# Two-layer transformer with differential attention, pooling and routed experts

A Trainium2 kernel in raw Bass, and a series of changes to it. Each change is traced through the code, then its result is given.

The kernel runs one instruction stream per engine and orders the streams, and dependent steps within a stream, by counted semaphores. Modulation, projections and sixteen attention units come first, with vector and scalar work alternating between two sets of small `stat` columns. Each expert layer then walks 32 experts in groups of three: `choose` builds selection matrices, `gather` and `spread` fill `xsT`, and `gate_up`, `transposes`, `down` and `combine` accumulate the result in banks 0 to 3. Expert weights rotate through three slots of `ring`. Experts with more than 64 tokens get further turns in a runtime loop of up to `OVER` = 7.

## The inputs

The reference program's inputs, by name, type and shape:

~~~text
x: float32 [1, 256, 1024]
c: float32 [1, 1024]
ctx: float32 [1, 256, 1024]
c_ctx: float32 [1024]
ada_w: float32 [2, 1024, 6144]
ada_b: float32 [2, 6144]
norm1_g: float32 [2, 1024]
norm2_g: float32 [2, 1024]
attn_w_in: float32 [1, 1024, 3072]
attn_w_out: float32 [1, 1024, 1024]
attn_q_gain: float32 [1, 64]
attn_k_gain: float32 [1, 64]
attn_lq1: float32 [1, 64]
attn_lk1: float32 [1, 64]
attn_lq2: float32 [1, 64]
attn_lk2: float32 [1, 64]
attn_sub_gain: float32 [1, 128]
pool_w_in: float32 [1, 1024, 1024]
pool_w_group: float32 [1, 4, 256, 256]
pool_scale: float32 [1, 1024]
pool_w_out: float32 [1, 1024, 1024]
router_w: float32 [1024, 32]
router_b: float32 [32]
moe_w_gate: float32 [2, 32, 1024, 512]
moe_w_up: float32 [2, 32, 1024, 512]
moe_w_down: float32 [2, 32, 512, 1024]
~~~

## The kernel

This version passes the check below. Parts that the changes do not touch are left out, as marked.

~~~python
import math
from contextlib import ExitStack
import numpy as np
import concourse.bass as bass
from concourse import mybir
F32 = mybir.dt.float32
BF16 = mybir.dt.bfloat16
I32 = mybir.dt.int32
ALU = mybir.AluOpType
ACT = mybir.ActivationFunctionType
AX = mybir.AxisListType.X
P = 128
D = 1024
KC = D // P
SEQ = 256
NT = SEQ // P
HEADS, HD = 8, 64
EPS = 1e-6
LAM_INIT = 0.8 - 0.6 * math.exp(-0.3 * 0)
SCALE = HD ** -0.5
NE, NG, PER_G = 32, 4, 8
FF = 512
SLOTS = 64
OVER = (2 * SEQ) // (SLOTS + 1)
GRP = 3
BODY = 2 * GRP
TURNS = NE // BODY
GW = GRP * SLOTS
WINDOWS = (2, 4, 8, 16)
PAD = max(WINDOWS) // 2
UP = SEQ + 2 * PAD
C_ID, C_TRI, C_ONES, C_SEL = 0, 128, 256, 384
C_IOTA = 512
C_STACK = C_IOTA + GW
C_W4 = C_STACK + 32
C_W32 = C_W4 + 4
C_BASE = C_W32 + 32
C_DELTA = C_BASE + 32
C_TILE = C_DELTA + 32
N_CONST = C_TILE + 8
V_C, V_N1, V_N2, V_PS, V_SUB, V_ADA = 0, 16, 32, 48, 56, 57
N_VEC = V_ADA + 64
R_QG, R_KG, R_LQ, R_RB = 0, 64, 128, 384
N_ROW = 416
COL_PARTS = (0, 1, 3, 4)
# ... lines 46 to 70 left out
def program(nc, x_d, ctx_d, ada_w, ada_b, w_in, w_out, pool_in, pool_grp, pool_out, router_w,
            w_gate, w_up, w_down, vec_d, row_d, const_d, rope_d, inv_n_d, out_d):
    stack = ExitStack()
    with stack:
        def sb(name, n, dt=F32):
            return stack.enter_context(nc.sbuf_tensor(name, [P, n], dt))
        def sem(name):
            return stack.enter_context(nc.semaphore(name))
        ring = sb("ring", 36864)
        X = sb("X", 2048)
        HT = sb("HT", 4096)
        KT = sb("KT", 4096)
        QT = sb("QT", 2048)
        TMP = sb("TMP", 2048)
# ... lines 85 to 92 left out
        PS = stack.enter_context(nc.psum_tensor("PS", [P, 8, 512], F32))
        def bank(i, n=1):
            return PS[:, i, :] if n == 1 else PS[:, i:i + n, :].rearrange("p b n -> p (b n)")
# ... lines 96 to 100 left out
        def unit(i):
            return ring[:, 8192 * i:8192 * (i + 1)].rearrange("p (k n) -> p k n", k=8)
# ... lines 103 to 147 left out
        def rt(i, n=64):
            return TMP[:, 64 * i:64 * i + n]
        def t2(ap):
            return ap.rearrange("p (t e) -> p t e", t=NT)
# ... lines 152 to 165 left out
        def ust(b, i, n=1):
            return stat[:, 50 + 10 * b + i:50 + 10 * b + i + n]
        def oss(b):
            return stat[:, 70 + b:71 + b]
        def oms(b):
            return stat[:, 72 + b:73 + b]
        def col(l, what):
            c = 32 * l + 8 * what
            return cols[:, c:c + 8]
        def bias_col(i):
            l, p = divmod(i, 6)
            c = V_ADA + 8 * (4 * l + COL_PARTS.index(p))
            return vec[:, c:c + 8]
# ... lines 179 to 192 left out
        pin_in, pout_in, invn_in, u_done, up_ready, d_ready, y1_done, y1_ready, po_done = (
            sem(n) for n in ("pin_in", "pout_in", "invn_in", "u_done", "up_ready", "d_ready", "y1_done", "y1_ready", "po_done"))
        out_stored, borders = sem("out_stored"), sem("borders")
        class Layer:
            def __init__(self, l):
                self.l = l
                self.gu_in = [sem(f"gu_in{l}_{i}") for i in range(3)]
                self.dn_in = [sem(f"dn_in{l}_{i}") for i in range(3)]
                (self.shifted, self.parts, self.sg_done, self.s_ready, self.xg_done, self.xs_done, self.gu_done,
                 self.silu_done, self.h_ready, self.tr_done, self.t_ready, self.dn_done, self.y_ready, self.acc_done) = (
                    sem(f"{n}{l}") for n in ("shifted", "parts", "sg_done", "s_ready", "xg_done", "xs_done", "gu_done",
                                             "silu_done", "h_ready", "tr_done", "t_ready", "dn_done", "y_ready", "acc_done"))
                (self.ov_in, self.ov_shift, self.ov_parts, self.ov_sg, self.ov_s, self.ov_xg, self.ov_xs, self.ov_gu,
                 self.ov_silu, self.ov_h, self.ov_tr, self.ov_t, self.ov_y) = (
                    sem(f"ov_{n}{l}") for n in ("in", "shift", "parts", "sg", "s", "xg", "xs", "gu", "silu", "h", "tr", "t", "y"))
            def slot(self, e):
                return (e + self.l) % 3
        layers = [Layer(0), Layer(1)]
        ov_slot = [L.slot(NE - 1) for L in layers]
        block = stack.enter_context(nc.Block())
        @block.sync
        def _(sp):
            def rows_of(w, c0, n):
                return w.rearrange("(k p) n -> p k n", p=P)[:, :, c0:c0 + n]
            def load_expert(L, e, s):
                sp.dma_start(gu_w[s][:, :, 0, :], w_gate[L.l, e].rearrange("(k p) f -> p k f", p=P)).then_inc(L.gu_in[s], 16)
                sp.dma_start(gu_w[s][:, :, 1, :], w_up[L.l, e].rearrange("(k p) f -> p k f", p=P)).then_inc(L.gu_in[s], 16)
                sp.dma_start(dn_w[s], w_down[L.l, e].rearrange("(c p) n -> p c n", p=P)).then_inc(L.dn_in[s], 16)
            def load_freed(L, e, s):
                sp.wait_ge(L.gu_done, e - 2)
                sp.wait_ge(L.dn_done, e - 2)
                load_expert(L, e, s)
            sp.dma_start(vec[:, :], vec_d).then_inc(vec_in, 16)
            sp.dma_start(ctx_sb, ctx_d[0].rearrange("(t p) d -> p t d", p=P)).then_inc(ctx_in, 16)
            sp.dma_start(x_sb, x_d[0].rearrange("(t p) d -> p t d", p=P)).then_inc(x_in, 16)
            def load_ada(i):
                sp.dma_start(unit(i % 2), rows_of(ada_w[i // 6], D * (i % 6), D)).then_inc(ada_in[i], 16)
# ... lines 230 to 249 left out
            L = layers[0]
            sp.wait_ge(mod_mm, 12)
            load_expert(L, 0, 0)
            sp.wait_ge(oT_ready, 16)
            sp.wait_ge(mod_used, 12)
            load_expert(L, 2, 2)
            sp.wait_ge(op_done, 4)
            load_expert(L, 1, 1)
            for L in layers:
# ... lines 259 to 263 left out
                if L.l == 0:
                    sp.wait_ge(L.gu_done, 30)
                    sp.wait_ge(L.dn_done, 30)
                    sp.dma_start(pool_w, rows_of(pool_in[0], 0, D)).then_inc(pin_in, 16)
                    sp.dma_start(grp_w, pool_grp[0].rearrange("g (i p) n -> p g i n", p=P)).then_inc(pin_in, 16)
                    sp.wait_ge(L.gu_done, 31)
                    sp.wait_ge(L.dn_done, 31)
                    sp.dma_start(pout_w, rows_of(pool_out[0], 0, D)).then_inc(pout_in, 16)
                sp.wait_ge(L.gu_done, NE)
                sp.wait_ge(L.dn_done, NE)
                sp.wait_ge(routed, L.l + 1)
                n_ov = sp.value_load(ov_info[0:1, OVER:OVER + 1], min_val=0, max_val=OVER)
                with sp.Fori(0, OVER) as i:
                    with sp.If(i < n_ov):
                        sp.wait_ge(L.dn_done, NE + i)
                        e = sp.value_load(ov_info[0:1, bass.ds(i, 1)], min_val=0, max_val=NE - 1)
                        s = ov_slot[L.l]
                        sp.dma_start(gu_w[s][:, :, 0, :], w_gate[L.l, bass.ds(e, 1)].rearrange("o (k p) f -> p (o k) f", p=P)).then_inc(L.ov_in, 16)
                        sp.dma_start(gu_w[s][:, :, 1, :], w_up[L.l, bass.ds(e, 1)].rearrange("o (k p) f -> p (o k) f", p=P)).then_inc(L.ov_in, 16)
                        sp.dma_start(dn_w[s], w_down[L.l, bass.ds(e, 1)].rearrange("o (c p) n -> p (o c) n", p=P)).then_inc(L.ov_in, 16)
                if L.l == 0:
                    L1 = layers[1]
                    sp.wait_ge(L.acc_done, 1)
                    load_expert(L1, 0, L1.slot(0))
# ... lines 288 to 296 left out
            def inverse_root(n, ap):
                pool.wait_ge(ms_ready, n + 1)
                nc.gpsimd.tensor_tensor(ap, ap, mhalf[:, 0:ap.shape[1]], ALU.pow).then_inc(pow_done, 1)
# ... lines 300 to 308 left out
        def _(pe):
            mm, tr = nc.tensor.matmul, nc.tensor.transpose
            def ada_mm(i):
# ... lines 312 to 314 left out
                else:
                    pe.wait_ge(mod_used, i)
                for c in range(2):
                    for half in range(2):
# ... lines 319 to 323 left out
            def ada_fin(i):
                pe.wait_ge(mod_raw, i + 1)
                if i % 6 in COL_PARTS:
                    for k in range(KC):
                        ins = tr(PS[:, k // 4, 128 * (k % 4):128 * (k % 4) + 128], modraw[:, P * k:P * k + P], ident)
                else:
                    for half in range(2):
                        ins = mm(bank(half), sel, modraw[:, 512 * half:512 * half + 512], start=True, stop=True)
                ins.then_inc(mod_fin, 1)
# ... lines 333 to 349 left out
            def proj(n):
                which, t, u = ("k", n, 2) if n < 4 else ("v", n - 4, 0) if n < 8 else ("q", n - 8, 1)
                pe.wait_ge(w_in_s[which], 16)
                if n >= 2:
                    pe.wait_ge(proj_used, n - 1)
                for half in range(2):
                    for k in range(KC):
                        ins = mm(bank(4 + 2 * (n % 2) + half), hT[:, k, P * t:P * t + P],
                                 unit(u)[:, k, 512 * half:512 * half + 512], start=k == 0, stop=k == KC - 1)
                ins.then_inc(proj_done, 1)
            def kq_transpose(m):
                pe.wait_ge(qn_ready, m + 1)
                if m >= 1:
                    pe.wait_ge(kq_in, m)
                for h in range(HEADS):
                    ins = tr(PS[:, 2 + h // 4, P * (h % 4):P * (h % 4) + P], qn[:, P * h:P * h + P], ident)
                ins.then_inc(kq_tr, 1)
# ... lines 367 to 377 left out
            for u in range(18):
# ... lines 379 to 386 left out
                if 1 <= u <= 16:
                    v = u - 1
                    pe.wait_ge(w_ready, v + 1)
                    if v >= 1:
                        pe.wait_ge(wT_ready, v)
# ... lines 392 to 399 left out
                if u >= 2:
                    v = u - 2
                    pe.wait_ge(on_ready, v + 1)
                    tr(PS[:, 3, 128:256], o_n[:, v % 2, :], ident).then_inc(o_tr, 1)
                if 1 <= u <= 16:
                    v = u - 1
# ... lines 406 to 419 left out
            def norm_transpose(n):
                pe.wait_ge(xn_ready, 2 * n + 2)
                for k in range(KC):
                    if k >= 4:
                        pe.wait_ge((h2_v, h2_a)[k % 2], 4 * n + (k - 4) // 2 + 1)
                    for t in range(NT):
                        ins = tr(PS[:, 4 + k % 4, P * t:P * t + P], xn[:, t, P * k:P * k + P], ident)
                    ins.then_inc(nt_tr, 1)
                pe.wait_ge(h2_v, 4 * n + 4)
                pe.wait_ge(h2_a, 4 * n + 4)
# ... lines 430 to 448 left out
            def accumulate_zero(start):
                z = ccols[:, :].bitcast(BF16)
                for b in range(4):
                    ins = mm(bank(b), z[:, 0:128], z[:, :], start=start, stop=not start, skip_group_check=True)
                return ins
            def gather(k0, n, dst):
                for c in range(2):
                    for t in range(NT):
                        ins = mm(PS[:, dst, GW * c:GW * c + n], xn[:, t, P * (k0 + c):P * (k0 + c) + P], s01[:, t, 0:n],
                                 start=t == 0, stop=t == NT - 1)
                return ins
            def gate_up(s, xs, j, ks):
                for k in ks:
                    for f in range(2):
                        ins = mm(PS[64 * f:64 * f + 64, 4, :], xs[:, k, SLOTS * j:SLOTS * j + SLOTS],
                                 gu_w[s][:, k, :, 256 * f:256 * f + 256], start=k == 0, stop=k == KC - 1)
                return ins
            def transposes(g, j):
                for t in range(NT):
                    tr(PS[:, 5, P * t:P * t + P], g[:, t, j].rearrange("p a n -> p (a n)"), ident)
                for c in range(2):
                    ins = tr(PS[:, 5, 256 + P * c:256 + P * c + P], h_sb[:, P * c:P * c + P], ident)
                return ins
            def down(s):
                for c in range(4):
                    a, b = divmod(c, 2)
                    lhs = t_sb[:, 256 + P * b + 64 * a:256 + P * b + 64 * a + 64]
                    for f in range(2):
                        ins = mm(PS[64 * f:64 * f + 64, 6, :], lhs, dn_w[s][:, c, 512 * f:512 * f + 512],
                                 start=c == 0, stop=c == 3)
                return ins
            def combine():
                for t in range(NT):
                    for f in range(2):
                        r = slice(64 * f, 64 * f + 64)
                        ins = mm(bank(2 * t + f), t_sb[r, P * t:P * t + P], y_sb[r, :], start=False, stop=False,
                                 skip_group_check=True)
                return ins
            def experts(L):
                pe.wait_ge(L.s_ready, 1)
                for r in range(4):
                    if r >= 2:
                        pe.wait_ge(L.xs_done, r - 1)
                    gather(2 * r, GW, 7 - r % 2).then_inc(L.xg_done, 1)
                pe.wait_ge(routed, L.l + 1)
                accumulate_zero(True)
# ... lines 495 to 497 left out
                def step(e, c, it, last=False):
                    j, n = c % GRP, c + 1
                    pe.wait_ge(L.h_ready, e + 1)
                    transposes(sg[c // GRP % 2], j).then_inc(L.tr_done, 1)
                    if not last:
                        pe.wait_ge(L.gu_in[L.slot(n)], (2 * it + n // 3) * 32 + 32)
# ... lines 504 to 507 left out
                    pe.wait_ge(L.dn_in[L.slot(c)], (2 * it + c // 3) * 16 + 16)
                    down(L.slot(c)).then_inc(L.dn_done, 1)
                    more = not last and c < BODY and j < 2 and not isinstance(it, int)
                    if more:
                        if j == 0:
                            pe.wait_ge(L.s_ready, 2 * it + c // 3 + 2)
                        pe.wait_ge(L.xs_done, (2 * it + c // 3) * 4 + 4 + 2 * j)
                        gather(4 * j, GW, 7).then_inc(L.xg_done, 1)
                    if not last:
                        gate_up(L.slot(n), xsT[n // GRP % 2], n % GRP, range(4, KC)).then_inc(L.gu_done, 1)
                    pe.wait_ge(L.y_ready, e + 1)
                    combine()
                    if more:
                        pe.wait_ge(L.xs_done, (2 * it + c // 3) * 4 + 5 + 2 * j)
                        gather(4 * j + 2, GW, 7).then_inc(L.xg_done, 1)
                with pe.Fori(0, TURNS) as it:
                    for c in range(BODY):
                        step(BODY * it + c, c, it)
                step(BODY * TURNS, 0, TURNS)
                step(BODY * TURNS + 1, 1, TURNS, last=True)
                n_ov = pe.value_load(ov_info[0:1, OVER:OVER + 1], min_val=0, max_val=OVER)
                s = ov_slot[L.l]
                with pe.Fori(0, OVER) as i:
                    with pe.If(i < n_ov):
                        pe.wait_ge(L.ov_s, i + 1)
                        for r in range(4):
                            if r:
                                pe.wait_ge(L.ov_xs, 4 * i + r)
                            gather(2 * r, SLOTS, 7).then_inc(L.ov_xg, 1)
                        pe.wait_ge(L.ov_xs, 4 * i + 4)
                        pe.wait_ge(L.ov_in, 48 * i + 48)
                        gate_up(s, xsT[1], 0, range(KC)).then_inc(L.ov_gu, 1)
                        pe.wait_ge(L.ov_h, i + 1)
                        transposes(sg[1], 0).then_inc(L.ov_tr, 1)
                        pe.wait_ge(L.ov_t, i + 1)
                        down(s).then_inc(L.dn_done, 1)
                        pe.wait_ge(L.ov_y, i + 1)
                        combine()
                accumulate_zero(False).then_inc(L.acc_done, 1)
            norm_transpose(0)
            route_products(layers[0])
            experts(layers[0])
            norm_transpose(1)
            pe.wait_ge(pin_in, 32)
            for b in range(8):
# ... lines 553 to 580 left out
        def _(act):
            A = nc.scalar.activation
            act.dma_start(const[:, :], const_d).then_inc(const_in, 16)
            act.dma_start(rows, row_d[0].partition_broadcast(P)).then_inc(rows_in, 16)
            act.dma_start(rope_raw, rope_d.rearrange("p (a t d) -> p a t d", a=2, t=NT)).then_inc(rows_in, 16)
            act.wait_ge(vec_in, 16)
            act.wait_ge(zeroed, 1)
            A(ccols[:, :].rearrange("p (k m) -> p m k", m=32)[:, 0:2, :],
              vec[:, V_C:V_C + 16].rearrange("p (m k) -> p m k", m=2), ACT.Silu).then_inc(silu_c, 1)
            act.wait_ge(ctx_in, 16)
            for t in range(NT):
                if t:
                    act.wait_ge(ss_ready, t)
                A(sq, ctx_sb[:, t, :], ACT.Square, accum_out=ss0[:, t:t + 1]).then_inc(ss_ready, 1)
            act.wait_ge(x_in, 16)
            for t in range(NT):
                act.wait_ge(ss_ready, 2 + t)
                A(sq, x_sb[:, t, :], ACT.Square, accum_out=ss0[:, 2 + t:3 + t]).then_inc(ss_ready, 1)
            def mod_copy(i):
                act.wait_ge(mod_mm, i + 1)
                if i >= 1:
                    act.wait_ge(mod_fin, i)
                nc.scalar.copy(modraw, bank(0, 2)).then_inc(mod_raw, 1)
            mod_copy(0)
            mod_copy(1)
            act.wait_ge(lam_sum, 1)
            A(lam_s, lam_s, ACT.Exp).then_inc(lam_exp, 1)
            act.wait_ge(mod_used, 2)
            for k in range(KC):
                act.wait_ge(xt_c, k + 1)
# ... lines 611 to 614 left out
            def kq_copy(m):
                act.wait_ge(kq_tr, m + 1)
                dst = kT[:, :, P * m:P * m + P] if m < 4 else qT[:, :, P * (m - 4):P * (m - 4) + P]
                nc.scalar.copy(dst, bank(2, 2).rearrange("p (h t) -> p h t", h=HEADS)).then_inc(kq_in, 1)
            for n in range(10):
# ... lines 620 to 623 left out
                else:
                    m = n if n < 4 else n - 4
                    if m >= 1:
                        act.wait_ge(qn_ready, m)
                    nc.scalar.copy(raw, src).then_inc(proj_used, 1)
                    act.wait_ge(proj_used, n + 1)
# ... lines 630 to 639 left out
            for u in range(17):
                if u < 16:
                    b = u % 2
                    act.wait_ge(max_ready, u + 1)
                    if u >= 2:
                        act.wait_ge(w_ready, u - 1)
                    for m in range(2):
                        ins = A(probs[:, b, m, :], bank(4 + 2 * b + m), ACT.Exp, bias=ust(b, 2 + m),
# ... lines 648 to 658 left out
                if u >= 1:
                    act.wait_ge(pv_done, v + 1)
                    if v >= 2:
                        act.wait_ge(on_ready, v - 1)
                    nc.scalar.copy(o_sb[:, b, :], PS[:, 3, 0:128]).then_inc(o_ready, 1)
                    act.wait_ge(o_ready, 2 * v + 1)
                    A(o_junk, o_sb[:, b, :], ACT.Square, accum_out=oss(b)).then_inc(o_ready, 1)
            act.wait_ge(scored, 16)
            act.dma_start(rw, router_w.rearrange("(k p) e -> p k e", p=P)).then_inc(rw_in, 16)
            act.wait_ge(mod_used, 12)
            def norm_part(n, l, what):
                for t in range(NT):
                    act.wait_ge(x_upd, 4 * n + 2 * t + 2)
                    if n or t:
                        act.wait_ge(ssn_ready, 2 * n + t)
                    A(bank(0, 2), x_sb[:, t, :], ACT.Square, accum_out=ssn[:, t:t + 1]).then_inc(ssn_ready, 1)
                for k in range(1, KC, 2):
                    act.wait_ge(nt_tr, 8 * n + k + 1)
                    A(h2T[:, k, :], PS[:, 4 + k % 4, 0:256], ACT.Identity, bias=col(l, what + 1)[:, k:k + 1],
                      scale=col(l, what)[:, k:k + 1]).then_inc(h2_a, 1)
            def route_part(L):
                act.wait_ge(rt_part, L.l + 1)
                nc.scalar.copy(part_lg, PS[:, 0, 0:256]).then_inc(rt_sb, 1)
                act.wait_ge(lg_ready, L.l + 1)
                A(rt(0), rt(0), ACT.Exp).then_inc(lg_exp, 1)
            def spread(L, xs, k0, n, src):
                for c in range(2):
                    k = k0 + c
                    ins = A(xs[:, k, 0:n], PS[:, src, GW * c:GW * c + n], ACT.Identity,
                            bias=col(L.l, 3)[:, k:k + 1], scale=col(L.l, 2)[:, k:k + 1])
                return ins
            def experts(L):
                for r in range(4):
                    act.wait_ge(L.xg_done, r + 1)
                    spread(L, xsT[0], 2 * r, GW, 7 - r % 2).then_inc(L.xs_done, 1)
                act.wait_ge(L.gu_done, 1)
                A(silu_sb, PS[:, 4, 0:256], ACT.Silu).then_inc(L.silu_done, 1)
                def step(e, c, it, last=False):
# ... lines 697 to 700 left out
                    if more:
                        act.wait_ge(L.xg_done, (2 * it + c // 3) * 4 + 5 + 2 * j)
                        spread(L, xsT[(c // 3 + 1) % 2], 4 * j, GW, 7).then_inc(L.xs_done, 1)
                    if not last:
                        act.wait_ge(L.gu_done, e + 2)
                        act.wait_ge(L.h_ready, e + 1)
                        A(silu_sb, PS[:, 4, 0:256], ACT.Silu).then_inc(L.silu_done, 1)
                    if more:
                        act.wait_ge(L.xg_done, (2 * it + c // 3) * 4 + 6 + 2 * j)
                        spread(L, xsT[(c // 3 + 1) % 2], 4 * j + 2, GW, 7).then_inc(L.xs_done, 1)
                with act.Fori(0, TURNS) as it:
                    for c in range(BODY):
# ... lines 713 to 717 left out
                with act.Fori(0, OVER) as i:
                    with act.If(i < n_ov):
                        for r in range(4):
                            act.wait_ge(L.ov_xg, 4 * i + r + 1)
                            spread(L, xsT[1], 2 * r, SLOTS, 7).then_inc(L.ov_xs, 1)
                        act.wait_ge(L.ov_gu, i + 1)
                        A(silu_sb, PS[:, 4, 0:256], ACT.Silu).then_inc(L.ov_silu, 1)
                        act.wait_ge(L.ov_tr, i + 1)
                        nc.scalar.copy(t_sb, bank(5)).then_inc(L.ov_t, 1)
            norm_part(0, 0, 2)
            route_part(layers[0])
# ... lines 729 to 743 left out
            for t in range(NT):
                act.wait_ge(x_upd, 12 + 2 * t + 2)
                act.dma_start(out_d[0, P * t:P * t + P, :], x_sb[:, t, :]).then_inc(out_stored, 16)
            act.wait_ge(out_stored, 32)
        @block.vector
        def _(dve):
            V = nc.vector
            linked = [0]
            def link(ins):
                linked[0] += 1
                ins.then_inc(chain, 1)
                dve.wait_ge(chain, linked[0])
            V.memset(ccols[:, :], 0.0).then_inc(zeroed, 1)
            for a, src, dst in ((0, ctx_sb, ctx_sb), (1, x_sb, xn0)):
                dve.wait_ge(ss_ready, 2 * a + 2)
                V.tensor_scalar(ms0[:, 2 * a:2 * a + 2], ss0[:, 2 * a:2 * a + 2], 1.0 / D, EPS, ALU.mult, ALU.add).then_inc(ms_ready, 1)
                dve.wait_ge(pow_done, a + 1)
# ... lines 761 to 765 left out
            for a, r in ((0, R_QG), (2, R_KG)):
# ... lines 767 to 769 left out
                for t in range(NT):
                    to = tab[:, a + 1, t].rearrange("p (q h n) -> p q h n", q=2, h=2)
                    of = rope_raw[:, 1, t].rearrange("p (q h n) -> p q h n", q=2, h=2)
                    for h in range(2):
                        V.tensor_tensor(to[:, :, h], of[:, :, h], gh[:, :, 1 - h], ALU.mult)
            V.tensor_copy(rbias[:, :], rows[:, R_RB:R_RB + NE])
            lq = rows[:, R_LQ:R_LQ + 256].rearrange("p (a b n) -> p a b n", a=2, b=2)
            lt = lam_t.rearrange("p (a n) -> p a n", a=2)
            link(V.tensor_tensor(lt, lq[:, :, 0], lq[:, :, 1], ALU.mult))
            V.reduce_sum(lam_s, lt, AX).then_inc(lam_sum, 1)
            def mod_use(i):
                l, p = divmod(i, 6)
                dve.wait_ge(mod_fin, i + 1)
                if i:
                    dve.wait_ge(mod_used, i)
                if p not in COL_PARTS:
                    dve.wait_ge((bias0_in, bias1_in)[l], 32)
                    g = gate_row[2 * l + (p == 5)]
                    V.tensor_tensor(g, bank(0, 2), g, ALU.add).then_inc(mod_used, 1)
                    return
                parts = bank(0, 2).rearrange("p (k j m) -> p k j m", k=KC, j=4)
                who = 2 if i < 2 else 1
                for m in range(who):
                    ins = V.reduce_sum(nt_tmp[:, 8 * m:8 * m + 8], parts[:, :, :, m], AX)
                link(ins)
                q = COL_PARTS.index(p)
                for m in range(who):
                    to = col(2 if m else l, (1, 0, 3, 2)[q])
                    s = nt_tmp[:, 8 * m:8 * m + 8]
                    if q % 2 == 0:
                        ins = V.tensor_tensor(to, s, bias_col(i), ALU.add)
                    else:
                        ins = V.tensor_tensor(nt_tmp[:, 16 + 8 * m:24 + 8 * m], s, bias_col(i), ALU.add)
                if q % 2:
                    link(ins)
                    v0 = (V_N1 if q == 1 else V_N2) + 8 * l
                    for m in range(who):
                        to = col(2 if m else l, (1, 0, 3, 2)[q])
                        ins = V.scalar_tensor_tensor(to, nt_tmp[:, 16 + 8 * m:24 + 8 * m], 1.0, vec[:, v0:v0 + 8], ALU.add, ALU.mult)
                ins.then_inc(mod_used, 1)
            dve.wait_ge(vec_in, 16)
            mod_use(0)
            mod_use(1)
            dve.wait_ge(mod_used, 2)
            for k in range(KC):
                dve.wait_ge(xt_x, k + 1)
                V.tensor_scalar(hT[:, k, 0:256], PS[:, 4 + k % 2, 0:256], col(0, 0)[:, k:k + 1], col(0, 1)[:, k:k + 1],
                                ALU.mult, ALU.add).then_inc(h_x, 1)
            dve.wait_ge(lam_exp, 1)
            V.scalar_tensor_tensor(neglam, lam_s[:, 1:2], -LAM_INIT, lam_s[:, 0:1], ALU.add, ALU.subtract).then_inc(lam_done, 1)
            def kq_item(m):
                t = m if m < 4 else m - 4
                turned = m >= 4 or m < 2
                dve.wait_ge(sq_ready, m + 1)
                if m:
                    dve.wait_ge(qn_ready, m)
                link(V.reduce_sum(ssk, sq.rearrange("p (h d) -> p h d", d=HD), AX))
                V.tensor_scalar(msk, ssk, 1.0 / HD, EPS, ALU.mult, ALU.add).then_inc(ms_ready, 1)
                if turned:
                    a = 0 if m >= 4 else 2
                    r4 = raw.rearrange("p (h q s n) -> p h q s n", q=2, s=2, n=16)
                    b4 = rb.rearrange("p (h q s n) -> p h q s n", q=2, s=2, n=16)
                    sn = tab[:, a + 1, t].rearrange("p (q s n) -> p q s n", q=2, s=2)
                    V.tensor_tensor(ra.rearrange("p (h d) -> p h d", d=HD), raw.rearrange("p (h d) -> p h d", d=HD),
                                    tab[:, a, t].unsqueeze(1).broadcast_to([P, 16, HD]), ALU.mult)
# ... lines 835 to 845 left out
                V.tensor_tensor(qn.rearrange("p (h d) -> p h d", d=HD), ra.rearrange("p (h d) -> p h d", d=HD),
                                msk.unsqueeze(2).broadcast_to([P, 16, HD]), ALU.mult).then_inc(qn_ready, 1)
            for n in range(10):
                if 1 <= n <= 4:
                    mod_use(n + 1)
                if n < 4 or n >= 8:
                    kq_item(n if n < 4 else n - 4)
            dve.wait_ge(lam_done, 1)
            for u in range(18):
                b = u % 2
                if u < 16:
                    dve.wait_ge(scored, u + 1)
                    if u >= 2:
                        dve.wait_ge(w_ready, u - 1)
                    link(V.reduce_max(ust(b, 0, 2), PS[:, 4 + 2 * b:6 + 2 * b, :], AX))
                    V.tensor_scalar(ust(b, 2, 2), ust(b, 0, 2), -SCALE, None, ALU.mult).then_inc(max_ready, 1)
                if u >= 2:
                    v = u - 2
                    dve.wait_ge(o_tr, v + 1)
                    V.tensor_scalar(oT[:, v % 8, P * (v // 8):P * (v // 8) + P], PS[:, 3, 128:256],
                                    vec[:, V_SUB:V_SUB + 1], 1 - LAM_INIT, ALU.mult, ALU.mult).then_inc(oT_ready, 1)
                if u < 16:
                    dve.wait_ge(exp_done, u + 1)
                    link(V.reciprocal(ust(b, 6, 2), ust(b, 4, 2)))
                    link(V.tensor_scalar(ust(b, 8), ust(b, 7), neglam, None, ALU.mult))
                    if u >= 2:
                        dve.wait_ge(w_tr, u - 1)
                    link(V.tensor_scalar(wmix[:, b, :], probs[:, b, 0, :], ust(b, 6), None, ALU.mult))
                    V.scalar_tensor_tensor(wmix[:, b, :], probs[:, b, 1, :], ust(b, 8), wmix[:, b, :],
                                           ALU.mult, ALU.add).then_inc(w_ready, 1)
                if u < 12 and u % 2 == 1:
                    mod_use(6 + u // 2)
                if 1 <= u <= 16:
                    v = u - 1
                    c = v % 2
                    dve.wait_ge(o_ready, 2 * v + 2)
                    if v >= 2:
                        dve.wait_ge(on_ready, v - 1)
                    V.tensor_scalar(oms(c), oss(c), 1.0 / P, EPS, ALU.mult, ALU.add).then_inc(ms_ready, 1)
                    dve.wait_ge(pow_done, 8 + v + 1)
                    if v >= 2:
                        dve.wait_ge(o_tr, v - 1)
                    V.tensor_scalar(o_n[:, c, :], o_sb[:, c, :], oms(c), None, ALU.mult).then_inc(on_ready, 1)
            def residual(g, first, wait):
                for q in range(4):
                    wait(q)
                    if g or q:
                        dve.wait_ge(x_upd, 4 * g + q)
                    half = slice(512 * (q % 2), 512 * (q % 2) + 512)
                    link(V.tensor_tensor(res_t, bank(first + q), gate_row[g][:, half], ALU.mult))
                    xs = x_sb[:, q // 2, half]
                    V.tensor_tensor(xs, xs, res_t, ALU.add).then_inc(x_upd, 1)
            def norm_part(n, l, what):
                for t in range(NT):
                    dve.wait_ge(ssn_ready, 2 * n + t + 1)
                    dve.wait_ge(x_upd, 4 * n + 2 * t + 2)
                    V.tensor_scalar(msn[:, t:t + 1], ssn[:, t:t + 1], 1.0 / D, EPS, ALU.mult, ALU.add).then_inc(ms_ready, 1)
                    dve.wait_ge(pow_done, 24 + 2 * n + t + 1)
                    V.tensor_scalar(xn[:, t, :], x_sb[:, t, :], msn[:, t:t + 1], None, ALU.mult).then_inc(xn_ready, 1)
                for k in range(0, KC, 2):
                    dve.wait_ge(nt_tr, 8 * n + k + 1)
                    V.tensor_scalar(h2T[:, k, :], PS[:, 4 + k % 4, 0:256], col(l, what)[:, k:k + 1],
                                    col(l, what + 1)[:, k:k + 1], ALU.mult, ALU.add).then_inc(h2_v, 1)
            def across(ap, n=NE):
                return ap.unsqueeze(2).broadcast_to([P, NT, n])
            def row(c, n, m=NT):
                return const[:, c:c + n].unsqueeze(1).broadcast_to([P, m, n])
            def routing(L):
# ... lines 914 to 942 left out
                def g8(ap, tt):
                    return ap[:, tt].unsqueeze(2).broadcast_to([P, NG, PER_G])
                def e4(ap, tt):
                    return ap[:, tt].rearrange("p (g s) -> p g s", g=NG)
# ... lines 947 to 952 left out
                def first_largest(v, oh):
                    link(V.reduce_max(v, pm, AX))
                    link(V.tensor_tensor(t, pm, across(v), ALU.is_equal))
                    link(V.tensor_tensor(t, t, row(C_W32, NE), ALU.mult))
                    link(V.reduce_max(tm, t, AX))
                    link(V.tensor_tensor(oh, t, across(tm), ALU.is_equal))
# ... lines 959 to 976 left out
                link(V.tensor_scalar(pd, ranks, SLOTS - 0.5, None, ALU.is_ge))
                link(V.tensor_tensor(pd, pd, late.unsqueeze(1).broadcast_to([P, NT, NE]), ALU.mult))
                link(V.tensor_tensor(pd, pd, ranks, ALU.add))
                link(V.tensor_tensor(pd, pd, row(C_BASE, NE), ALU.add))
                for a, oh in ((0, oh1), (1, oh2)):
                    link(V.tensor_tensor(oh, pd, oh, ALU.mult))
                    link(V.reduce_sum(pos[:, 2 * a:2 * a + 2], oh, AX))
                link(V.tensor_tensor(cmp, cum.unsqueeze(1).broadcast_to([P, OVER, NE]),
                                     const[:, C_TILE:C_TILE + OVER].unsqueeze(2).broadcast_to([P, OVER, NE]), ALU.is_le))
                link(V.reduce_sum(tile_e[:, 0:OVER], cmp, AX))
                link(V.tensor_copy(tile_e[:, OVER:OVER + 1], cum[:, NE - 1:NE]))
                link(V.tensor_copy(ov_info[:, :], tile_e[:, 0:8]))
                V.tensor_copy(pcur, pos).then_inc(routed, 1)
                dve.wait_ge(routed, L.l + 1)
            def choose(n, g, parts, whole, binary, before=None):
                if before is not None:
                    dve.wait_ge(*before)
                for a in range(2):
                    for t in range(NT):
                        i = 2 * a + t
                        ins = V.tensor_scalar(part[a][:, t, 0:n], const[:, C_IOTA:C_IOTA + n], pcur[:, i:i + 1],
                                              gate[:, i:i + 1], ALU.is_equal, ALU.mult)
                ins.then_inc(parts[0], 1)
                dve.wait_ge(*parts)
                for t in range(NT):
                    first, second = (part[a][:, t, 0:n].rearrange("p (j n) -> p j n", n=SLOTS).unsqueeze(2)
                                     .broadcast_to([P, n // SLOTS, 2, SLOTS]) for a in range(2))
                    ins = V.tensor_tensor(g[:, t, 0:n // SLOTS], first, second, ALU.add)
                ins.then_inc(whole[0], 1)
                dve.wait_ge(*whole)
                V.tensor_scalar(s01[:, :, 0:n].rearrange("p t (j n) -> p t j n", n=SLOTS), g[:, :, 0:n // SLOTS, 0], 0.0, None,
                                ALU.is_gt).then_inc(binary, 1)
            def experts(L):
                choose(GW, sg[0], (L.parts, 1), (L.sg_done, 1), L.s_ready)
                def hidden(n):
                    dve.wait_ge(L.silu_done, n)
                    V.tensor_tensor(h_sb, silu_sb, PS[:, 4, 256:512], ALU.mult).then_inc(L.h_ready, 1)
                hidden(1)
                def step(e, c, it, last=False):
                    if not isinstance(it, int) and c % GRP == 0:
                        g = 2 * it + c // 3 + 1
                        V.tensor_scalar(pcur, pcur, -float(GW), None, ALU.add).then_inc(L.shifted, 1)
                        dve.wait_ge(L.shifted, g)
                        choose(GW, sg[(c // 3 + 1) % 2], (L.parts, g + 1), (L.sg_done, g + 1), L.s_ready, (L.s_ready, g))
                    dve.wait_ge(L.dn_done, e + 1)
                    V.tensor_copy(y_sb, bank(6)).then_inc(L.y_ready, 1)
                    if not last:
                        hidden(e + 2)
                with dve.Fori(0, TURNS) as it:
                    for c in range(BODY):
                        step(BODY * it + c, c, it)
                step(BODY * TURNS, 0, TURNS)
                step(BODY * TURNS + 1, 1, TURNS, last=True)
                link(V.tensor_scalar(pcur, pos, -float(NE * SLOTS - SLOTS), None, ALU.add))
                n_ov = dve.value_load(ov_info[0:1, OVER:OVER + 1], min_val=0, max_val=OVER)
                with dve.Fori(0, OVER) as i:
                    with dve.If(i < n_ov):
                        V.tensor_scalar(pcur, pcur, -float(SLOTS), None, ALU.add).then_inc(L.ov_shift, 1)
                        dve.wait_ge(L.ov_shift, i + 1)
                        choose(SLOTS, sg[1], (L.ov_parts, i + 1), (L.ov_sg, i + 1), L.ov_s)
                        dve.wait_ge(L.ov_silu, i + 1)
                        V.tensor_tensor(h_sb, silu_sb, PS[:, 4, 256:512], ALU.mult).then_inc(L.ov_h, 1)
                        dve.wait_ge(L.dn_done, NE + i + 1)
                        V.tensor_copy(y_sb, bank(6)).then_inc(L.ov_y, 1)
            residual(0, 4, lambda q: dve.wait_ge(op_done, q + 1))
            norm_part(0, 0, 2)
            V.memset(ccols[:, :], 0.0)
            routing(layers[0])
            experts(layers[0])
            residual(1, 0, lambda q: dve.wait_ge(layers[0].acc_done, 1))
            norm_part(1, 1, 0)
            V.memset(up, 0.0).then_inc(borders, 1)
# ... lines 1049 to 1066 left out
_DIRECT = ["x", "ctx", "ada_w", "ada_b", "attn_w_in", "attn_w_out", "pool_w_in", "pool_w_group", "pool_w_out",
           "router_w", "moe_w_gate", "moe_w_up", "moe_w_down"]
def kernel(**inputs):
# ... lines 1070 to 1072 left out
    def columns(v):
        return v.reshape(-1, KC, P).transpose(2, 0, 1).reshape(P, -1)
# ... lines 1075 to 1083 left out
    args = [nc.dram_tensor(f"in_{n}", v.shape, mybir.dt.from_np(v.dtype), kind="ExternalInput").ap() for n, v in arrays.items()]
    out = nc.dram_tensor("out", (1, SEQ, D), F32, kind="ExternalOutput").ap()
# ... lines 1086 to 1089 left out
~~~

## The check

Each version is built for the chip and then run in the instruction-level simulator with its race detector on. The run must end, and the outputs must be finite and agree with the reference within bounds. A version can fail by a data race (a PSUM bank conflict among them), a semaphore race, a deadlock, NaN or inf, wrong values, a read of memory that it has not written, or a refusal by the build. The simulator fills memory that was never written with NaN and refuses most reads of bytes that still belong to an earlier tile.

## Change 1, to the kernel above

~~~diff
--- before.py
+++ after.py
@@ -203,8 +203,8 @@
                     sem(f"{n}{l}") for n in ("shifted", "parts", "sg_done", "s_ready", "xg_done", "xs_done", "gu_done",
                                              "silu_done", "h_ready", "tr_done", "t_ready", "dn_done", "y_ready", "acc_done"))
                 (self.ov_in, self.ov_shift, self.ov_parts, self.ov_sg, self.ov_s, self.ov_xg, self.ov_xs, self.ov_gu,
-                 self.ov_silu, self.ov_h, self.ov_tr, self.ov_t, self.ov_y) = (
-                    sem(f"ov_{n}{l}") for n in ("in", "shift", "parts", "sg", "s", "xg", "xs", "gu", "silu", "h", "tr", "t", "y"))
+                 self.ov_silu, self.ov_h, self.ov_tr, self.ov_t, self.ov_dn, self.ov_y) = (
+                    sem(f"ov_{n}{l}") for n in ("in", "shift", "parts", "sg", "s", "xg", "xs", "gu", "silu", "h", "tr", "t", "dn", "y"))
             def slot(self, e):
                 return (e + self.l) % 3
         layers = [Layer(0), Layer(1)]
@@ -275,7 +275,8 @@
                 n_ov = sp.value_load(ov_info[0:1, OVER:OVER + 1], min_val=0, max_val=OVER)
                 with sp.Fori(0, OVER) as i:
                     with sp.If(i < n_ov):
-                        sp.wait_ge(L.dn_done, NE + i)
+                        sp.wait_ge(L.ov_gu, i)
+                        sp.wait_ge(L.ov_dn, i)
                         e = sp.value_load(ov_info[0:1, bass.ds(i, 1)], min_val=0, max_val=NE - 1)
                         s = ov_slot[L.l]
                         sp.dma_start(gu_w[s][:, :, 0, :], w_gate[L.l, bass.ds(e, 1)].rearrange("o (k p) f -> p (o k) f", p=P)).then_inc(L.ov_in, 16)
@@ -531,8 +532,7 @@
                     with pe.If(i < n_ov):
                         pe.wait_ge(L.ov_s, i + 1)
                         for r in range(4):
-                            if r:
-                                pe.wait_ge(L.ov_xs, 4 * i + r)
+                            pe.wait_ge(L.ov_xs, 4 * i + r)
                             gather(2 * r, SLOTS, 7).then_inc(L.ov_xg, 1)
                         pe.wait_ge(L.ov_xs, 4 * i + 4)
                         pe.wait_ge(L.ov_in, 48 * i + 48)
@@ -540,7 +540,7 @@
                         pe.wait_ge(L.ov_h, i + 1)
                         transposes(sg[1], 0).then_inc(L.ov_tr, 1)
                         pe.wait_ge(L.ov_t, i + 1)
-                        down(s).then_inc(L.dn_done, 1)
+                        down(s).then_inc(L.ov_dn, 1)
                         pe.wait_ge(L.ov_y, i + 1)
                         combine()
                 accumulate_zero(False).then_inc(L.acc_done, 1)
@@ -780,8 +780,6 @@
             def mod_use(i):
                 l, p = divmod(i, 6)
                 dve.wait_ge(mod_fin, i + 1)
-                if i:
-                    dve.wait_ge(mod_used, i)
                 if p not in COL_PARTS:
                     dve.wait_ge((bias0_in, bias1_in)[l], 32)
                     g = gate_row[2 * l + (p == 5)]
@@ -821,8 +819,6 @@
                 t = m if m < 4 else m - 4
                 turned = m >= 4 or m < 2
                 dve.wait_ge(sq_ready, m + 1)
-                if m:
-                    dve.wait_ge(qn_ready, m)
                 link(V.reduce_sum(ssk, sq.rearrange("p (h d) -> p h d", d=HD), AX))
                 V.tensor_scalar(msk, ssk, 1.0 / HD, EPS, ALU.mult, ALU.add).then_inc(ms_ready, 1)
                 if turned:
@@ -1033,10 +1029,11 @@
                     with dve.If(i < n_ov):
                         V.tensor_scalar(pcur, pcur, -float(SLOTS), None, ALU.add).then_inc(L.ov_shift, 1)
                         dve.wait_ge(L.ov_shift, i + 1)
-                        choose(SLOTS, sg[1], (L.ov_parts, i + 1), (L.ov_sg, i + 1), L.ov_s)
+                        dve.wait_ge(L.ov_xg, 4 * i)
+                        choose(SLOTS, sg[1], (L.ov_parts, i + 1), (L.ov_sg, i + 1), L.ov_s, (L.ov_s, i))
                         dve.wait_ge(L.ov_silu, i + 1)
                         V.tensor_tensor(h_sb, silu_sb, PS[:, 4, 256:512], ALU.mult).then_inc(L.ov_h, 1)
-                        dve.wait_ge(L.dn_done, NE + i + 1)
+                        dve.wait_ge(L.ov_dn, i + 1)
                         V.tensor_copy(y_sb, bank(6)).then_inc(L.ov_y, 1)
             residual(0, 4, lambda q: dve.wait_ge(op_done, q + 1))
             norm_part(0, 0, 2)
~~~

The change counts overflow `down` products on a new semaphore, `ov_dn`, revises the overflow loop's waits, and drops the vector engine's waits on `mod_used` in `mod_use` and `qn_ready` in `kq_item`. Two things are to be checked: whether `ov_gu` and `ov_dn` order each reload of `gu_w` and `dn_w` after their last reads, and whether `mod_fin` and `sq_ready` order reuse of `nt_tmp` and `ssk`.

Each overflow turn of the tensor engine raises `ov_gu` once, on the last product of `gate_up`, and `ov_dn` once, on the last product of `down`. The Trainium skill's TensorE page has matmuls complete in program order. The reload of turn `i` awaits `i` on both, so turns 0 to `i - 1` have finished reading `gu_w` and `dn_w`. Turn 0 awaits zero, but `sp.wait_ge(L.gu_done, NE)` and `sp.wait_ge(L.dn_done, NE)` cover all 32 experts. The added waits for `4 * i` on `ov_xg` and `ov_xs` and `i` on `ov_s` match four and one increments per earlier turn.

`mod_use(i - 1)` raises `mod_used` to `i` on its last instruction. `ada_mm(i)` holds at `pe.wait_ge(mod_used, i)`; `mod_copy(i)` then awaits `mod_mm`, and `ada_fin(i)` awaits `mod_raw` before raising `mod_fin` to `i + 1`. So `mod_fin` already implies the dropped count. `kq_item(m - 1)` ends by raising `qn_ready` to `m`, which the scalar engine awaits before item `m` enters `raw` on its way to `sq_ready`. Hence `ssk` is free.

Verdict: it passes the check.

Result: the version passed the check.

## Change 2, on top of change 1

~~~diff
--- before.py
+++ after.py
@@ -532,7 +532,8 @@
                     with pe.If(i < n_ov):
                         pe.wait_ge(L.ov_s, i + 1)
                         for r in range(4):
-                            pe.wait_ge(L.ov_xs, 4 * i + r)
+                            if r:
+                                pe.wait_ge(L.ov_xs, 4 * i + r)
                             gather(2 * r, SLOTS, 7).then_inc(L.ov_xg, 1)
                         pe.wait_ge(L.ov_xs, 4 * i + 4)
                         pe.wait_ge(L.ov_in, 48 * i + 48)
@@ -780,6 +781,8 @@
             def mod_use(i):
                 l, p = divmod(i, 6)
                 dve.wait_ge(mod_fin, i + 1)
+                if i:
+                    dve.wait_ge(mod_used, i)
                 if p not in COL_PARTS:
                     dve.wait_ge((bias0_in, bias1_in)[l], 32)
                     g = gate_row[2 * l + (p == 5)]
@@ -819,6 +822,8 @@
                 t = m if m < 4 else m - 4
                 turned = m >= 4 or m < 2
                 dve.wait_ge(sq_ready, m + 1)
+                if m:
+                    dve.wait_ge(qn_ready, m)
                 link(V.reduce_sum(ssk, sq.rearrange("p (h d) -> p h d", d=HD), AX))
                 V.tensor_scalar(msk, ssk, 1.0 / HD, EPS, ALU.mult, ALU.add).then_inc(ms_ready, 1)
                 if turned:
~~~

The change skips the tensor engine's `ov_xs` wait before the first `gather` of an overflow turn and puts back the vector engine's waits on `mod_used` in `mod_use` and `qn_ready` in `kq_item`. Two things are to be checked: whether the previous turn's last `spread` has read bank 7 before that `gather` writes it, and whether earlier calls raise `mod_used` and `qn_ready` to the counts awaited.

An overflow turn makes four calls of `gather(2 * r, SLOTS, 7)`, and each `spread` that reads bank 7 raises `ov_xs` once, four per turn. Ahead of `gate_up`, turn `i - 1` runs `pe.wait_ge(L.ov_xs, 4 * i + 4)`, which with its own index asks for `4 * i`. That is the count skipped at `r = 0` of turn `i`. The tensor engine has passed it before it reaches the new `gather`, so the previous turn's last `spread` has read the bank. In turn 0 the skipped wait asked for zero and ordered nothing.

`mod_use` is called with 0 and 1, then 2 to 5 for `n` from 1 to 4, then 6 to 11 for odd `u` below 12. Both of its branches raise `mod_used` exactly once, so call `i` follows `i` increments and `dve.wait_ge(mod_used, i)` is met. `kq_item` runs with `m` from 0 to 3, then 4 and 5, and ends each call with one increment of `qn_ready`. Waits for 1 to 5 therefore each have their producer already issued.

Verdict: it passes the check.

Result: the version passed the check.

## Change 3, to the kernel above

~~~diff
--- before.py
+++ after.py
@@ -879,8 +879,6 @@
                     v = u - 1
                     c = v % 2
                     dve.wait_ge(o_ready, 2 * v + 2)
-                    if v >= 2:
-                        dve.wait_ge(on_ready, v - 1)
                     V.tensor_scalar(oms(c), oss(c), 1.0 / P, EPS, ALU.mult, ALU.add).then_inc(ms_ready, 1)
                     dve.wait_ge(pow_done, 8 + v + 1)
                     if v >= 2:
@@ -889,8 +887,6 @@
             def residual(g, first, wait):
                 for q in range(4):
                     wait(q)
-                    if g or q:
-                        dve.wait_ge(x_upd, 4 * g + q)
                     half = slice(512 * (q % 2), 512 * (q % 2) + 512)
                     link(V.tensor_tensor(res_t, bank(first + q), gate_row[g][:, half], ALU.mult))
                     xs = x_sb[:, q // 2, half]
~~~

The change removes two waits of the vector engine on its own semaphores: `on_ready` before `oms(c)` is written, and `x_upd` before each product in `residual` after the very first. Two things are to be checked: whether the `o_ready` wait places the write of `oms(c)` after its last use two units earlier, and whether each addition has read `res_t` before the next product overwrites it.

For unit `v` the scalar engine raises `o_ready` to `2 * v + 1` with the copy into `o_sb` and to `2 * v + 2` with the square. Ahead of the copy stands `act.wait_ge(on_ready, v - 1)`. Unit `v - 2` raises that count with the multiplication that fills `o_n`, the last reader of the same `oms(c)`. So `dve.wait_ge(o_ready, 2 * v + 2)` still orders the write of `oms(c)`.

In `residual`, `link` holds the addition until the product is in `res_t`. The addition reads `res_t` and raises only `x_upd`, which this engine no longer awaits here. For `g = 0`, after the addition of `q = 0`, the next line to pass is `wait(1)`, which is `op_done` at 2. That announces a filled bank and says nothing of the addition. The product of `q = 1` then writes `res_t`, and its `chain` wait comes only afterwards. The Trainium skill's VectorE page calls the gap between Vector operations no data-visibility fence, so queue order does not replace the wait. The overwrite of `res_t` races with the read.

Verdict: it fails with a data race.

Result: the version failed with a data race.

~~~text
RaceCondition: Single-core race (core 0)
WRITE(KT) without proper synchronization with prior op READ(KT) which is DVE instruction #240, but this WRITE is only synchronized with DVE instructions through #239.
Prior Instruction I-3866 : DVE TensorTensor wait:S[chain]>=94 out=[dt.float32@X_set:[[2048, 128], [1, 512]]] in=[dt.float32@X_set:[[2048, 128], [1, 512]], dt.float32@KT_set+3584:[[4096, 128], [1, 512]]] op=AluOpType.add  update:S[x_upd]++1
Current Instruction I-3868 : DVE TensorTensor wait:S[op_done]>=2 out=[dt.float32@KT_set+3584:[[4096, 128], [1, 512]]] in=[dt.float32@PS_set+2560:[[4096, 128], [1, 512]], dt.float32@TMP_set+512:[[2048, 128], [1, 512]]] op=AluOpType.mult  update:S[chain]++1
~~~

## Change 4, on top of change 2

~~~diff
--- before.py
+++ after.py
@@ -532,8 +532,7 @@
                     with pe.If(i < n_ov):
                         pe.wait_ge(L.ov_s, i + 1)
                         for r in range(4):
-                            if r:
-                                pe.wait_ge(L.ov_xs, 4 * i + r)
+                            pe.wait_ge(L.ov_xs, 4 * i + r)
                             gather(2 * r, SLOTS, 7).then_inc(L.ov_xg, 1)
                         pe.wait_ge(L.ov_xs, 4 * i + 4)
                         pe.wait_ge(L.ov_in, 48 * i + 48)
@@ -856,8 +855,6 @@
                 b = u % 2
                 if u < 16:
                     dve.wait_ge(scored, u + 1)
-                    if u >= 2:
-                        dve.wait_ge(w_ready, u - 1)
                     link(V.reduce_max(ust(b, 0, 2), PS[:, 4 + 2 * b:6 + 2 * b, :], AX))
                     V.tensor_scalar(ust(b, 2, 2), ust(b, 0, 2), -SCALE, None, ALU.mult).then_inc(max_ready, 1)
                 if u >= 2:
@@ -880,8 +877,6 @@
                     v = u - 1
                     c = v % 2
                     dve.wait_ge(o_ready, 2 * v + 2)
-                    if v >= 2:
-                        dve.wait_ge(on_ready, v - 1)
                     V.tensor_scalar(oms(c), oss(c), 1.0 / P, EPS, ALU.mult, ALU.add).then_inc(ms_ready, 1)
                     dve.wait_ge(pow_done, 8 + v + 1)
                     if v >= 2:
~~~

The change makes the tensor engine wait on `ov_xs` before every overflow `gather`, and removes the vector engine's waits on `w_ready` and `on_ready` in the attention loop. Two things are to be checked: whether the `scored` wait places the rewrite of the `ust(b, ...)` columns after their last use two units earlier, and whether the `o_ready` wait does the same for `oms(c)`.

Unit `u - 2` shares its `ust(b, ...)` columns with unit `u`; the last instruction to use them there reads `ust(b, 8)` and raises `w_ready` to `u - 1`. In its turn `u - 1` the tensor engine stops at `pe.wait_ge(w_ready, v + 1)` with `v = u - 2`, the same count, before it goes on to turn `u`, whose scores the vector engine awaits as `scored` at `u + 1`. Columns 0 to 3 are free earlier still: `Exp` takes 2 and 3 as bias, after the multiplication that makes them from 0 and 1, and turn `u - 2` itself passed `exp_done` at `u - 1`. Columns 6 to 8 are rewritten after `exp_done` at `u + 1`, and that `Exp` sits behind `act.wait_ge(w_ready, u - 1)`.

For `oms(c)`, the multiplication of unit `v - 2` reads it and raises `on_ready` to `v - 1`. The scalar engine awaits that count before the copy and square that bring `o_ready` to `2 * v + 2`, so the rewrite follows the read. The `ov_xs` wait at `r = 0` asks for `4 * i`, already awaited ahead of the previous turn's `gate_up`, so it cannot block.

Verdict: it passes the check.

Result: the version passed the check.
